# A change to a kernel

A Trainium2 kernel in raw Bass. Each change is traced through the code before it is run; then its result is given, and at the end why.

## The inputs

From the reference program:

~~~python
D_MODEL = 2048
BATCH = 1
SEQ = 256
DEPTH = 2
GRID_W = 64
CTX_LEN = 256
N_MIXERS = 2
N_SSD = (DEPTH + 1) // 2
N_MLA = DEPTH // 2
SSD_EXPAND = 2
D_INNER = SSD_EXPAND * D_MODEL
SSD_HEAD_DIM = 64
SSD_HEADS = D_INNER // SSD_HEAD_DIM
SSD_GROUPS = 8
SSD_STATE = 128
SSD_CONV = 5
SSD_CHUNK = 128
SSD_GN = SSD_GROUPS * SSD_STATE
CONV_CH = D_INNER + 2 * SSD_GN
SSD_IN = 2 * D_INNER + 2 * SSD_GN + 2 * SSD_HEADS
DT_MIN = 1e-3
DT_MAX = 1e-1
MLA_HEADS = 16
Q_RANK = 512
KV_RANK = 512
QK_NOPE = 128
QK_ROPE = 64
V_DIM = 128
MLA_GATE = MLA_HEADS * V_DIM
MLA_IN = Q_RANK + KV_RANK + QK_ROPE + MLA_GATE
ATTN_BLOCK = 128
ROPE_BASE = 10000.0
ALPHA = (2 * DEPTH) ** 0.25
BETA = (8 * DEPTH) ** -0.25
LN_EPS = 1e-5
RMS_EPS = 1e-6
kernel_name = 'hybrid_ssd_mla_deepnorm_prefix'
_drawn_inputs = setup_inputs
def setup_inputs(seed: int = 0) -> dict:
    key = jax.random.key(seed)
    ks = iter(jax.random.split(key, 40))
    def nrm(shape, scale):
        return jax.random.normal(next(ks), shape, jnp.float32) * scale
    def unif(shape, lo, hi):
        return jax.random.uniform(next(ks), shape, jnp.float32, lo, hi)
    dt0 = jnp.exp(unif((N_SSD, 2, SSD_HEADS), math.log(DT_MIN), math.log(DT_MAX)))
    return {
        'x': nrm((BATCH, SEQ, D_MODEL), 1.0),
        'c': nrm((BATCH, D_MODEL), 1.0),
        'ctx': nrm((BATCH, CTX_LEN, D_MODEL), 1.0),
        'c_ctx': nrm((D_MODEL,), 1.0),
        'ada_w': nrm((DEPTH, D_MODEL, 3 * D_MODEL), D_MODEL ** -0.5),
        'ada_b': nrm((DEPTH, 3 * D_MODEL), 0.02),
        'ln_g': 1.0 + nrm((DEPTH, D_MODEL), 0.05),
        'ln_b': nrm((DEPTH, D_MODEL), 0.02),
        'ssd_w_in': nrm((N_SSD, D_MODEL, SSD_IN), D_MODEL ** -0.5),
        'ssd_conv_w': nrm((N_SSD, SSD_CONV, CONV_CH), SSD_CONV ** -0.5),
        'ssd_conv_b': nrm((N_SSD, CONV_CH), 0.02),
        'ssd_dt_bias': dt0 + jnp.log(-jnp.expm1(-dt0)),
        'ssd_a_log': jnp.log(unif((N_SSD, 2, SSD_HEADS), 1.0, 16.0)),
        'ssd_d': 1.0 + nrm((N_SSD, SSD_HEADS), 0.1),
        'ssd_norm_w': 1.0 + nrm((N_SSD, D_INNER), 0.05),
        'ssd_w_out': nrm((N_SSD, D_INNER, D_MODEL), BETA * D_INNER ** -0.5),
        'mla_w_in': nrm((N_MLA, D_MODEL, MLA_IN), D_MODEL ** -0.5),
        'mla_q_norm': 1.0 + nrm((N_MLA, Q_RANK), 0.05),
        'mla_kv_norm': 1.0 + nrm((N_MLA, KV_RANK), 0.05),
        'mla_w_uq': nrm((N_MLA, Q_RANK, MLA_HEADS * (QK_NOPE + QK_ROPE)), Q_RANK ** -0.5),
        'mla_w_ukv': nrm((N_MLA, KV_RANK, MLA_HEADS * (QK_NOPE + V_DIM)), KV_RANK ** -0.5),
        'mla_w_o': nrm((N_MLA, MLA_GATE, D_MODEL), BETA * MLA_GATE ** -0.5),
    }
def setup_inputs(seed=0):
    import zlib
    import numpy as np
    out = dict(_drawn_inputs(seed))
    spreads = {}
    factors = {'ctx': 3.468,
     'ada_b': 5.238,
     'ssd_conv_b': 8.0,
     'ssd_d': 8.0,
     'ssd_norm_w': 5.28,
     'mla_q_norm': 8.0,
     'mla_kv_norm': 8.0}
    for name, (base, spread) in spreads.items():
        noise = np.random.default_rng([zlib.crc32(name.encode()), seed]).standard_normal(out[name].shape)
        drawn = base * np.exp(spread * noise) if base else spread * noise
        out[name] = __import__('jax').numpy.asarray(drawn.astype(out[name].dtype))
    for name, factor in factors.items():
        out[name] = (out[name] * factor).astype(out[name].dtype)
    return out
~~~

## The kernel

This version passes the check below. Parts that the changes do not touch are left out, as marked.

~~~python
from contextlib import ExitStack
import numpy as np
import concourse.bass as bass
from concourse import mybir
F32 = mybir.dt.float32
F32R = mybir.dt.float32r
ALU = mybir.AluOpType
ACT = mybir.ActivationFunctionType
AX = mybir.AxisListType
P = 128
D = 2048
KT = D // P
T = 512
TC = 256
NC = T // P
GROUPS = 8
GT = 4
HG = 8
HD = 64
TAPS = 5
RING = 4
UNIT = 1024
RANK = 512
HEADS = 16
SCALE = (128 + 64) ** -0.5
ALPHA = 4 ** 0.25
LN_EPS = 1e-5
RMS_EPS = 1e-6
DT_UNITS = 2
PROJ_UNITS = 20
WOUT_AT = DT_UNITS + GROUPS * PROJ_UNITS
WOUT_UNITS = 16
EARLY = WOUT_UNITS - 2
EARLY_FROM = 4
MLA_AT = WOUT_AT + 4 * WOUT_UNITS
GATE_UNITS = 32
LATENT_UNITS = 18
HEAD_AT = MLA_AT + GATE_UNITS + LATENT_UNITS
HEAD_UNITS = 7
WO_AT = HEAD_AT + 4 * HEAD_UNITS
WO_UNITS = 8
UNITS = WO_AT + 4 * WO_UNITS
SPLIT_AHEAD = 3
# ... lines 44 to 49 left out
XCM = 4
ADAL = 64
ADA_K = D // GROUPS
ADA_UNITS = 16
ADA_DOTS = 8
CONV_AT = 0
NORM_AT = CONV_AT + GROUPS * 36
ADA0_AT = NORM_AT + 32
ADAL_AT = ADA0_AT + 32
LNG_AT = ADAL_AT + 64
LNB_AT = LNG_AT + 16
QN_AT = LNB_AT + 16
KVN_AT = QN_AT + 4
COND_AT = KVN_AT + 4
PARS = COND_AT + 32
DT_ROW, WST_ROW, ECS_ROW, ETOT_ROW, A_ROW, D_ROW = 0, 8, 16, 24, 32, 40
TAB_ROWS = 41
LINKS_PER_GROUP = 49
STEPS = [(0, 0), (0, 1), (0, 2), (0, 3), (1, 1), (1, 0), (1, 3), (1, 2)]
DIAG = [0, 1, 3, 2]
READS_STATE = [n for n in range(8) if n not in (0, 4)]
MAKES_STATE = [n for n in range(8) if n not in (3, 7)]
SUM_BANK = [3, 6]
SCORE_BANK = [4, 5, 0, 1]
X_BANK = [6, 7, 4, 5]
class Step:
    def __init__(self, eng, sem):
        self.eng, self.sem, self.base, self.n = eng, sem, 0, 0
    def link(self, ins):
        self.n += 1
        ins.then_inc(self.sem, 1)
        self.eng.wait_ge(self.sem, self.base + self.n)
    def enter(self, i, start, per):
        self.base, self.n = i * per + start, 0
    def leave(self, turns, start, per):
        assert self.n == per, f"{self.n} links in a turn"
        self.base, self.n = start + turns * per, 0
def program(nc, hbm):
    with ExitStack() as ctx:
        def sem(name):
            return ctx.enter_context(nc.semaphore(name))
        place = [-(-nc.sbuf_base // 32) * 32]
        def sb(name, shape, dtype=F32):
            t = nc.alloc_sbuf_tensor_at(name, [P] + shape, dtype, offset=place[0])
            place[0] += int(np.prod(shape)) * 4
            place[0] = -(-place[0] // 32) * 32
            assert place[0] <= nc.sbuf_usable_end, (name, place[0])
            return t
# ... lines 98 to 110 left out
        stat = sb("stat", [64])
# ... lines 112 to 127 left out
        xbc = sb("xbc", [6, T])
# ... lines 129 to 154 left out
        r_x = sb("r_x", [2, D])
# ... lines 156 to 190 left out
        rows1 = sb("rows1", [2, D])
        bn_out = sb("bn_out", [2, 24])
        ps = ctx.enter_context(nc.psum_tensor("ps", [P, 8, T], F32))
# ... lines 194 to 200 left out
        hi_ready, lo_ready, w_used = sem("hi_ready"), sem("lo_ready"), sem("w_used")
# ... lines 202 to 213 left out
        conv_done, silu_done = sem("conv_done"), sem("silu_done")
# ... lines 215 to 242 left out
        hq_act, hq_dve = sem("hq_act"), sem("hq_dve")
        qrot_full, qr_ready = sem("qrot_full"), sem("qr_ready")
        s_full, max_ready, p_ready, p_scaled = (
            sem("s_full"), sem("max_ready"), sem("p_ready"), sem("p_scaled"))
        pt_full, pt_ready, o_full, o_taken, ogh_ready, ogl_ready = (
            sem("pt_full"), sem("pt_ready"), sem("o_full"), sem("o_taken"),
            sem("ogh_ready"), sem("ogl_ready"))
        out_taken, rows1_loaded, fvar_ready, froot_ready, out_ready, stored = (
            sem("out_taken"), sem("rows1_loaded"), sem("fvar_ready"), sem("froot_ready"),
            sem("out_ready"), sem("stored"))
        dve_step = sem("dve_step")
# ... lines 254 to 256 left out
            def load_unit(s, slot, first=False):
                if not first:
                    sp.wait_ge(lo_ready, s - RING + 1)
                sp.dma_start(raw[:, slot, :], hbm["stream"][s]).then_inc(raw_loaded[slot], 16)
# ... lines 261 to 290 left out
            def load_ada(g, n):
                for u in (2 * n, 2 * n + 1):
                    if u >= 2:
                        sp.wait_ge(ada_used, g * ADA_UNITS * ADA_DOTS + (u - 1) * ADA_DOTS)
                    elif not isinstance(g, int) or g > 0:
                        sp.wait_ge(ada_used, g * ADA_UNITS * ADA_DOTS + (u - 1) * ADA_DOTS)
                    sp.dma_start(ada[:, u % 2], hbm["ada"][g * ADA_UNITS + u]).then_inc(ada_loaded[u % 2], 16)
            def load_cond(g):
                if not isinstance(g, int) or g > 0:
                    sp.wait_ge(ada_used, g * ADA_UNITS * ADA_DOTS)
                sp.dma_start(condg[:], hbm["cond_groups"][g].to_broadcast([P, 2, ADA_K])).then_inc(condg_loaded, 16)
            def load_group(g):
                for j in range(PROJ_UNITS):
                    load_unit(DT_UNITS + PROJ_UNITS * (g + 1) + j, (DT_UNITS + j) % RING)
                    if j == 6:
                        load_cond(g)
                    if j % 2 == 0 and j >= 8:
                        load_ada(g, j // 2 - 4)
                load_ada(g, 6)
                load_ada(g, 7)
# ... lines 311 to 353 left out
        def _(pool):
            def low(s, slot):
                pool.wait_ge(hi_ready, s + 1)
                nc.gpsimd.tensor_tensor(w_lo[:, slot], raw[:, slot], w_hi[:, slot].bitcast(F32),
                                        ALU.subtract).then_inc(lo_ready, 1)
            def low_u(layer, buffers):
                for k in range(KT):
                    pool.wait_ge(uhi_ready, layer * KT + k + 1)
                    nc.gpsimd.tensor_tensor(u_lo[:, k], buffers[:, k % 2], u_hi[:, k].bitcast(F32),
                                            ALU.subtract).then_inc(u_ready, 1)
            ahead = DT_UNITS + PROJ_UNITS + SPLIT_AHEAD
            for s in range(ahead):
                if s == DT_UNITS:
                    low_u(0, utmp0)
                low(s, s % RING)
            def group(g, proj):
                for j in range(PROJ_UNITS):
                    if 2 <= j < 2 + NC:
                        c = j - 2
                        pool.wait_ge(xtok_ready, g * NC + NC)
                        pool.wait_ge(yt_full, g * GT)
                        pool.wait_ge(slice_ready, g + 1)
                        heads = lambda ap: ap.rearrange("p (h d) -> p h d", h=HG)
                        nc.gpsimd.tensor_tensor(heads(y[:, c]), heads(xtok[:, c]), gt[:, D_ROW, :].unsqueeze(
                            2).to_broadcast([P, HG, HD]), ALU.mult).then_inc(dx_ready, 1)
                    h, odd = divmod(j, 2)
                    if odd and h < 8:
                        c = DIAG[h // 2]
                        pool.wait_ge(slice_ready, g + 1)
                        pool.wait_ge(seg_full, g * 8 + h)
                        for n, a in enumerate((a_hi, a_lo)):
                            for d in range(2):
                                heads = a[:, 2 * c + d, h % 2 * 4:h % 2 * 4 + 4].bitcast(F32)
                                ins = nc.gpsimd.tensor_tensor(
                                    am[:, n, d], tri[:, d].bitcast(F32).unsqueeze(1).to_broadcast([P, 4, P]),
                                    heads.unsqueeze(2).to_broadcast([P, 4, P]), ALU.mult)
                        ins.then_inc(am_ready, 1)
                    if proj:
                        low(g * PROJ_UNITS + (ahead + j), (ahead + j) % RING)
                    elif 0 <= j - EARLY_FROM < EARLY:
                        s = WOUT_AT + SPLIT_AHEAD + j - EARLY_FROM
                        low(s, s % RING)
            pool.wait_ge(consts_ready, 1)
            group(0, True)
            with pool.Fori(1, GROUPS - 1) as i:
                group(i, True)
            group(GROUPS - 1, False)
            at = WOUT_AT + SPLIT_AHEAD + EARLY
            end = MLA_AT + SPLIT_AHEAD
            with pool.Fori(0, (end - at) // RING) as i:
                for q in range(RING):
                    low(i * RING + (at + q), (at + q) % RING)
            for s in range(end - (end - at) % RING, end):
                low(s, s % RING)
            low_u(1, utmp1)
            with pool.Fori(0, (UNITS - end) // RING) as i:
                for q in range(RING):
                    low(i * RING + (end + q), (end + q) % RING)
            for s in range(UNITS - (UNITS - end) % RING, UNITS):
                low(s, s % RING)
        @block.scalar
        def _(act):
            def split_high(s, slot, turn=None, first=False):
                act.wait_ge(raw_loaded[slot], 16 * turn)
                if not first:
                    act.wait_ge(w_used, s - RING + 1)
                nc.scalar.activation(w_hi[:, slot], raw[:, slot], ACT.Copy).then_inc(hi_ready, 1)
            def split_at(base, off, n):
                s = base + off
                split_high(s if n is None else n * RING + s, s % RING,
                           turn=(s // RING + 1) if n is None else n + (s // RING + 1),
                           first=n is None and s < RING)
            act.wait_ge(par_loaded, 16)
            nc.scalar.activation(cond[:], par[:, COND_AT:COND_AT + 32].rearrange("p (k v) -> p k v", v=2),
                                 ACT.Silu).then_inc(cond_ready, 1)
            act.wait_ge(cond_loaded, 16)
            nc.scalar.activation(cond_rows[:], cond_rows[:], ACT.Silu).then_inc(cond_ready, 1)
            for s in range(DT_UNITS):
                split_at(0, s, None)
# ... lines 433 to 451 left out
            def evac_tile(g, t):
                act.wait_ge(w_used, DT_UNITS + PROJ_UNITS * g + 2 * t + 2)
                if not (isinstance(g, int) and g == 0 and t < 2):
                    act.wait_ge(conv_done, 6 * g + t - 1)
                else:
                    act.wait_ge(pads_clear, 1)
                nc.scalar.activation(pad[:, t % 2, :, 2:2 + TC],
                                     ps[:, t % 4].rearrange("p (s n) -> p s n", s=2),
                                     ACT.Copy).then_inc(tile_evac, 1)
                act.wait_ge(tile_evac, 10 * g + t + 1)
                act.wait_ge(taps_ready, g + 1)
                if not (isinstance(g, int) and g == 0):
                    act.wait_ge(silu_done, 6 * g)
                    act.wait_ge(xt_full, NC * g)
                    act.wait_ge(bt_full, g)
                    act.wait_ge(cbs_ready, g)
                nc.scalar.activation(xbc[:, t].rearrange("p (s n) -> p s n", s=2), pad[:, t % 2, :, 0:TC],
                                     ACT.Identity, scale=convg[:, 5 * t:5 * t + 1],
                                     bias=convg[:, 30 + t:31 + t]).then_inc(tap_ready, 1)
            def silu_tiles(g):
                for t in range(6):
                    act.wait_ge(conv_done, 6 * g + t + 1)
                    nc.scalar.activation(xbc[:, t], xbc[:, t], ACT.Silu).then_inc(silu_done, 1)
            def silu_z(g):
                for c in range(NC):
                    act.wait_ge(w_used, DT_UNITS + PROJ_UNITS * (g + 1))
                    nc.scalar.activation(sz[:, c], ps[:, c], ACT.Silu).then_inc(tile_evac, 1)
            for j in range(PROJ_UNITS):
                split_at(DT_UNITS, j + SPLIT_AHEAD, None)
                if j % 2 == 0 and 2 <= j < 14:
                    evac_tile(0, j // 2 - 1)
                if j == 5:
                    act.wait_ge(cs_diff, 1)
                    nc.scalar.activation(tab[:, ECS_ROW:ECS_ROW + 8].rearrange("p r h -> p (r h)"), ps[:, 5], ACT.Exp).then_inc(cs_exp, 1)
                    nc.scalar.activation(tab[:, ETOT_ROW:ETOT_ROW + 8].rearrange("p r h -> p (r h)"), ps[:, 6], ACT.Exp).then_inc(cs_exp, 1)
                    nc.scalar.activation(xw[:], xw[:], ACT.Exp).then_inc(cs_exp, 1)
            silu_tiles(0)
            silu_z(0)
            def y_high(u):
                u = u % WOUT_UNITS
                nc.scalar.activation(yr_hi[:, u % 2], y_all[:, 2 * u:2 * u + 2], ACT.Copy).then_inc(yhi_ready, 1)
            def group(g, proj):
                for j in range(PROJ_UNITS):
                    if not proj and j == EARLY_FROM - 1:
                        act.wait_ge(bt_full, GROUPS)
                        act.wait_ge(cbs_ready, GROUPS)
                        act.wait_ge(y_loaded[0], 16)
                        y_high(0)
                    if not proj and 0 <= j - EARLY_FROM < EARLY:
                        u = j - EARLY_FROM
                        s = WOUT_AT + u + SPLIT_AHEAD
                        split_high(s, s % RING, turn=s // RING + 1)
# ... lines 504 to 506 left out
                    if proj:
                        s = DT_UNITS + PROJ_UNITS + j + SPLIT_AHEAD
                        act.wait_ge(raw_loaded[s % RING], 16 * (s // RING + 1) + g * 16 * (PROJ_UNITS // RING))
                        act.wait_ge(w_used, g * PROJ_UNITS + (s - RING + 1))
                        nc.scalar.activation(w_hi[:, s % RING], raw[:, s % RING], ACT.Copy).then_inc(hi_ready, 1)
                        if j % 2 == 0 and 2 <= j < 14:
# ... lines 513 to 517 left out
                            act.wait_ge(gated, NC * g)
                            nc.scalar.activation(xtok[:, c], ps[:, X_BANK[c]], ACT.Copy).then_inc(xtok_ready, 1)
                    if j == 2:
                        act.wait_ge(bt_full, g + 1)
                        act.wait_ge(st_full, 6 * g)
                        nc.scalar.activation(btok[:].rearrange("p c n -> p (c n)"), ps[:, 6], ACT.Copy).then_inc(btok_ready, 1)
                    if j == 3:
                        act.wait_ge(condg_loaded, 16 * g + 16)
                        nc.scalar.activation(condg[:], condg[:], ACT.Silu).then_inc(condg_ready, 1)
                    if j % 2 == 0 and 2 <= j < 18:
                        h = j // 2 - 1
                        act.wait_ge(seg_full, 8 * g + h + 1)
                        act.wait_ge(yd_full, 8 * g + max(h - 1, 0))
                        nc.scalar.activation(em[:, h % 2].rearrange("p a n -> p (a n)"), ps[:, 4 + h % 2],
                                             ACT.Exp).then_inc(decay_ready, 1)
                    if j in (13, 15, 17, 19):
                        m = (j - 13) // 2
                        c = STEPS[4 + m][1]
                        act.wait_ge(gated, NC * g + m + 1)
                        nc.scalar.activation(sz[:, c], y[:, c], ACT.Square,
                                             accum_out=stat[:, c:c + 1]).then_inc(sq_done, 1)
                act.wait_ge(var_ready, g + 1)
                nc.scalar.activation(stat[:, 8:12], stat[:, 4:8], ACT.Sqrt).then_inc(root_ready, 1)
                if proj:
                    silu_tiles(g + 1)
                    silu_z(g + 1)
                for k in range(GT):
                    act.wait_ge(yt_full, GT * g + k + 1)
                    dst = y_t[:, k] if proj else y_all[:, GT * g + k]
                    nc.scalar.activation(dst, ps[:, 4 + k], ACT.Copy, scale=normg[:, k:k + 1]).then_inc(yt_evac, 1)
                if proj:
                    act.wait_ge(yt_evac, GT * g + GT)
                    act.dma_start(hbm["y"][g], y_t[:]).then_inc(y_spilled, 16)
            group(0, True)
            with act.Fori(1, GROUPS - 1) as i:
                group(i, True)
            group(GROUPS - 1, False)
            act.wait_ge(yt_evac, GT * GROUPS)
            y_high(EARLY)
            for b in range(4):
# ... lines 558 to 568 left out
            act.wait_ge(lnvar_ready, 1)
            nc.scalar.activation(stat[:, 20:24], stat[:, 16:20], ACT.Sqrt).then_inc(lnroot_ready, 1)
            for k in range(KT):
                act.wait_ge(utmp_ready, k + 1)
                nc.scalar.activation(u_hi[:, k], utmp1[:, k % 2], ACT.Copy).then_inc(uhi_ready, 1)
            with act.Fori(0, 4) as i:
                for t in range(4):
                    for half in range(2):
                        s = MLA_AT + 2 * t + half + SPLIT_AHEAD
                        split_high(i * 8 + s, s % RING, turn=i * 2 + (s // RING + 1))
                    act.wait_ge(w_used, i * 8 + (MLA_AT + 2 * t + 2))
                    nc.scalar.activation(gates[:, bass.ds(i * 4 + t, 1), :].rearrange("p a n -> p (a n)"),
                                         ps[:, t, 0:TC], ACT.Silu).then_inc(gt_taken, 1)
            lat = MLA_AT + GATE_UNITS
            for j in range(LATENT_UNITS):
                s = lat + j + SPLIT_AHEAD
                split_high(s, s % RING, turn=s // RING + 1)
                if j % 2 == 1:
                    t = j // 2
                    act.wait_ge(w_used, lat + j + 1)
                    if t == 0:
                        act.wait_ge(x1_ready, 1)
# ... lines 591 to 610 left out
            for b in range(4):
                for j in range(HEAD_UNITS):
                    s = HEAD_AT + b * HEAD_UNITS + j + SPLIT_AHEAD
                    split_high(s, s % RING, turn=s // RING + 1)
                    if j < 2:
                        act.wait_ge(w_used, s - SPLIT_AHEAD + 1)
                        act.wait_ge(s_full, 8 * b)
                        nc.scalar.activation(qn[:, 2 * j:2 * j + 2].rearrange("p a n -> p (a n)"), ps[:, j], ACT.Copy).then_inc(hq_act, 1)
                    if j in (3, 4):
                        act.wait_ge(w_used, s - SPLIT_AHEAD + 1)
                        for n in range(2):
                            nc.scalar.activation(kn[:, 2 * (j - 3) + n], ps[:, 3 + 2 * (j - 3) + n], ACT.Copy).then_inc(hq_act, 1)
                act.wait_ge(w_used, HEAD_AT + HEAD_UNITS * (b + 1))
                act.wait_ge(o_full, 4 * b)
                for n in range(2):
                    nc.scalar.activation(v[:, n], ps[:, n], ACT.Copy).then_inc(hq_act, 1)
                def exp_scores(n):
                    m = 8 * b + n
                    act.wait_ge(max_ready, m + 1)
                    if m >= 2:
                        act.wait_ge(pt_full, m - 1)
                    nc.scalar.activation(prob[:, n % 2], ps[:, SCORE_BANK[n % 4]], ACT.Exp, bias=stat[:, 32 + n:33 + n],
                                         scale=SCALE, accum_out=stat[:, 40 + n:41 + n]).then_inc(p_ready, 1)
                def gated_high(hh):
                    act.wait_ge(o_taken, 4 * b + hh + 1)
                    nc.scalar.activation(og_hi[:, 4 * b + hh], sq[:, hh % 2, 0:TC], ACT.Copy).then_inc(ogh_ready, 1)
# ... lines 637 to 647 left out
            act.wait_ge(fvar_ready, 1)
            nc.scalar.activation(stat[:, 28:30], stat[:, 24:26], ACT.Sqrt).then_inc(froot_ready, 1)
        @block.vector
        def _(dve):
# ... lines 652 to 685 left out
            def modulate(k, dst, src, scale, shift):
                if k >= 2:
                    dve.wait_ge(u_ready, KT + k - 1)
                for s in range(2):
                    ins = vec.tensor_scalar(dst[:, s * TC:s * TC + TC], src[:, s * TC:s * TC + TC],
                                            scale[:, s:s + 1], shift[:, s:s + 1], ALU.mult, ALU.add)
                    if s == 0:
                        link(ins)
                return ins.then_inc(utmp_ready, 1)
# ... lines 695 to 697 left out
            def conv_weights(g_next):
                if isinstance(g_next, int):
                    src = par[:, CONV_AT + 36 * g_next:CONV_AT + 36 * g_next + 36]
                else:
                    src = par[:, bass.ds(g_next * 36 + CONV_AT, 36)]
                if not isinstance(g_next, int) or g_next > 0:
                    dve.wait_ge(tap_ready, 6 * g_next)
                vec.tensor_copy(convg[:], src).then_inc(taps_ready, 1)
                dve.wait_ge(taps_ready, g_next + 1)
# ... lines 707 to 738 left out
            def conv(g, t):
                out = xbc[:, t].rearrange("p (s n) -> p s n", s=2)
                dve.wait_ge(tap_ready, 6 * g + t + 1)
                for j in range(1, TAPS):
                    ins = vec.scalar_tensor_tensor(out=out, in0=pad[:, t % 2, :, j:j + TC],
                                                   scalar=convg[:, 5 * t + j:5 * t + j + 1], in1=out,
                                                   op0=ALU.mult, op1=ALU.add)
                    if j < TAPS - 1:
                        link(ins)
                ins.then_inc(conv_done, 1)
            for t in range(6):
                conv(0, t)
            def y_low(count, u):
                dve.wait_ge(yhi_ready, count)
                u = u % WOUT_UNITS
                vec.tensor_tensor(yr_lo[:, u % 2], y_all[:, 2 * u:2 * u + 2], yr_hi[:, u % 2].bitcast(F32),
                                  ALU.subtract).then_inc(ylo_ready, 1)
            def group(g, proj):
# ... lines 757 to 781 left out
                def state_x(n):
                    d, c = STEPS[n]
                    dve.wait_ge(st_full, 6 * g + len([m for m in MAKES_STATE if m < n]))
                    vec.tensor_tensor(heads(xw[:]), heads(xtok[:, c]), per_head(WST_ROW + 2 * c + d),
                                      ALU.mult).then_inc(xw_ready, 1)
# ... lines 787 to 857 left out
                vec.tensor_scalar(stat[:, 4:8], stat[:, 0:4], 1.0 / T, RMS_EPS, ALU.mult,
                                  ALU.add).then_inc(var_ready, 1)
                dve.wait_ge(root_ready, g + 1)
                link(vec.reciprocal(stat[:, 12:16], stat[:, 8:12]))
# ... lines 862 to 864 left out
                ada_share(7)
                vec.tensor_tensor(modl[:], modl[:], part[:], ALU.add).then_inc(ada_taken, 1)
            group(0, True)
            start = step.base + step.n
# ... lines 869 to 878 left out
            def add_block(block, bank):
                col = bass.ds(block * T, T)
                for c in range(NC):
                    dve.wait_ge(w_used, block * WOUT_UNITS + (WOUT_AT + WOUT_UNITS))
                    link(vec.tensor_tensor(wtmp[:, c % 2], ps[:, bank + c], gate0[:, c // 2, col], ALU.mult))
                    rows = (r_c if c < 2 else r_x)[:, c % 2, col]
                    vec.scalar_tensor_tensor(out=rows, in0=rows, scalar=ALPHA, in1=wtmp[:, c % 2],
                                             op0=ALU.mult, op1=ALU.add).then_inc(wo_taken, 1)
            def block_stats(block):
                for c in range(NC):
                    dve.wait_ge(wo_taken, block * NC + (c + 1))
                    ins = vec.bn_stats(bn[:, c, bass.ds(block * 6, 6)],
                                       (r_c if c < 2 else r_x)[:, c % 2, bass.ds(block * T, T)])
                link(ins)
# ... lines 893 to 913 left out
            def normalise(stats, n, var_sem, root_sem, at):
                for c in range(n):
                    link(vec.bn_aggr(stat[:, 48 + 2 * c:50 + 2 * c], stats[:, c]))
                    ins = vec.tensor_scalar(stat[:, at + c:at + c + 1], stat[:, 49 + 2 * c:50 + 2 * c], LN_EPS, None, ALU.add)
                ins.then_inc(var_sem, 1)
                dve.wait_ge(root_sem, 1)
                link(vec.reciprocal(stat[:, 56:56 + n], stat[:, at + 4:at + 4 + n]))
# ... lines 921 to 923 left out
            for c in range(4):
                vec.tensor_scalar(rows[c], rows[c], stat[:, 48 + 2 * c:49 + 2 * c], stat[:, 56 + c:57 + c],
                                  ALU.subtract, ALU.mult).then_inc(ln_ready, 1)
            link(vec.tensor_scalar(us[:], modl[:, 32:48], 1.0, None, ALU.add))
            link(vec.tensor_tensor(ub[:], us[:], par[:, LNB_AT:LNB_AT + 16].unsqueeze(2).to_broadcast([P, KT, 2]), ALU.mult))
# ... lines 929 to 942 left out
            for m in range(2):
                n = (TC, T)[m]
                dve.wait_ge(sq_used, 4 * m + 4)
                vec.tensor_scalar(rsd[:, m, 0:n], ps[:, SUM_BANK[m], 0:n], 1.0 / RANK, RMS_EPS, ALU.mult,
                                  ALU.add).then_inc(msv_ready, 1)
            for m in range(2):
                n = (TC, T)[m]
# ... lines 950 to 956 left out
                                             op1=ALU.mult).then_inc(cn_ready, 1)
                for t in range(4):
                    hi, lo = ((cq_hi, cq_lo), (ckv_hi, ckv_lo))[m]
                    dve.wait_ge(chi_ready, 4 * m + t + 1)
                    vec.tensor_tensor(lo[:, t], (cq, ckv)[m][:, t], hi[:, t].bitcast(F32),
                                      ALU.subtract).then_inc(clo_ready, 1)
            dve.wait_ge(krot_full, 1)
            dve.wait_ge(trig_loaded, 16)
            vec.tensor_tensor(sq[:, 0, 0:TC], ps[:, 7, 0:TC], trig[:, 1], ALU.mult)
            link(vec.tensor_tensor(kr[:, TC:T], kr[:, TC:T], trig[:, 0], ALU.mult))
            vec.tensor_tensor(kr[:, TC:T], kr[:, TC:T], sq[:, 0, 0:TC], ALU.add).then_inc(kr_ready, 1)
            for b in range(4):
                dve.wait_ge(w_used, HEAD_AT + HEAD_UNITS * b + 3)
                dve.wait_ge(s_full, 8 * b)
                vec.tensor_copy(qr[:].rearrange("p a n -> p (a n)"), ps[:, 2]).then_inc(hq_dve, 1)
                dve.wait_ge(w_used, HEAD_AT + HEAD_UNITS * (b + 1))
                dve.wait_ge(o_full, 4 * b)
                for n in range(2):
                    vec.tensor_copy(v[:, 2 + n], ps[:, 2 + n]).then_inc(hq_dve, 1)
                dve.wait_ge(qrot_full, b + 1)
                dve.wait_ge(hq_dve, 3 * b + 1)
                both = lambda ap: ap.unsqueeze(1).to_broadcast([P, 2, TC])
                vec.tensor_tensor(qrt[:], ps[:, 7].rearrange("p (a n) -> p a n", a=2), both(trig[:, 1]), ALU.mult)
                link(vec.tensor_tensor(qr[:], qr[:], both(trig[:, 0]), ALU.mult))
                vec.tensor_tensor(qr[:], qr[:], qrt[:], ALU.add).then_inc(qr_ready, 1)
                def max_scores(n):
                    m = 8 * b + n
                    dve.wait_ge(s_full, m + 1)
                    link(vec.reduce_max(stat[:, 32 + n:33 + n], ps[:, SCORE_BANK[n % 4]], AX.X))
                    vec.tensor_scalar(stat[:, 32 + n:33 + n], stat[:, 32 + n:33 + n], -SCALE, None,
                                      ALU.mult).then_inc(max_ready, 1)
                def scale_probs(n):
                    m = 8 * b + n
                    dve.wait_ge(p_ready, m + 1)
                    link(vec.reciprocal(stat[:, 40 + n:41 + n], stat[:, 40 + n:41 + n]))
                    vec.tensor_scalar(prob[:, n % 2], prob[:, n % 2], stat[:, 40 + n:41 + n], None,
                                      ALU.mult).then_inc(p_scaled, 1)
                def take_transposed(n):
                    m = 8 * b + n
                    dve.wait_ge(pt_full, m + 1)
                    if n % 2 == 0 and m >= 2:
                        dve.wait_ge(o_full, m // 2)
                    vec.tensor_copy(prob_t[:, :, n % 2 * P:n % 2 * P + P],
                                    ps[:, 6].rearrange("p (k q) -> p k q", k=4)).then_inc(pt_ready, 1)
                def gate_output(hh):
                    hd = 4 * b + hh
                    dve.wait_ge(o_full, hd + 1)
                    if hd >= 2:
                        dve.wait_ge(ogl_ready, hd - 1)
                    vec.tensor_tensor(sq[:, hh % 2, 0:TC], ps[:, 7, 0:TC], gates[:, hd], ALU.mult).then_inc(o_taken, 1)
                    dve.wait_ge(ogh_ready, hd + 1)
                    vec.tensor_tensor(og_lo[:, hd], sq[:, hh % 2, 0:TC], og_hi[:, hd].bitcast(F32),
                                      ALU.subtract).then_inc(ogl_ready, 1)
                max_scores(0)
                for n in range(8):
# ... lines 1012 to 1019 left out
            dve.wait_ge(x1_ready, 1)
            vec.memset(stat[:, 63:64], 0.0).then_inc(out_taken, 4)
            for nb in range(4):
                for c in range(2):
                    dve.wait_ge(w_used, WO_AT + WO_UNITS * (nb + 1))
                    cols = slice(nb * T, nb * T + T)
                    link(vec.tensor_tensor(sq[:, c], ps[:, 2 * (nb % 2) + c], gate1[:, cols], ALU.mult))
                    ins = vec.scalar_tensor_tensor(out=r_x[:, c, cols], in0=r_x[:, c, cols], scalar=ALPHA,
                                                   in1=sq[:, c], op0=ALU.mult, op1=ALU.add)
                    ins.then_inc(out_taken, 1)
                for c in range(2):
                    dve.wait_ge(out_taken, 4 + 2 * nb + c + 1)
                    ins = vec.bn_stats(bn_out[:, c, 6 * nb:6 * nb + 6], r_x[:, c, cols])
                link(ins)
            normalise(bn_out, 2, fvar_ready, froot_ready, 24)
            dve.wait_ge(rows1_loaded, 32)
            for c in range(2):
                link(vec.tensor_scalar(r_x[:, c], r_x[:, c], stat[:, 48 + 2 * c:49 + 2 * c],
                                       stat[:, 56 + c:57 + c], ALU.subtract, ALU.mult))
                link(vec.tensor_tensor(r_x[:, c], r_x[:, c], rows1[:, 0], ALU.mult))
                vec.tensor_tensor(r_x[:, c], r_x[:, c], rows1[:, 1], ALU.add).then_inc(out_ready, 1)
        @block.tensor
        def _(pe):
            mm = nc.tensor.matmul
            def product(out, lhs, rhs, first, last):
                mm(out, lhs[0], rhs[0], start=first, stop=False)
                mm(out, lhs[0], rhs[1], start=False, stop=False)
                return mm(out, lhs[1], rhs[0], start=False, stop=last)
            def weights(slot, cols):
                view = lambda w: w[:, slot].rearrange("p (k n) -> p k n", n=cols)
                return view(w_hi), view(w_lo)
            pe.wait_ge(cond_ready, 1)
            for n in range(ADA0 + 2 * ADA0_LAG):
                if n in ADA0_ON_PE:
                    m = ADA0_ON_PE.index(n)
                    pe.wait_ge(ada0_loaded[n % ADA0_RING], 16 * (n // ADA0_RING + 1))
# ... lines 1056 to 1062 left out
                if n % 2 == 1 and kt >= 0:
# ... lines 1064 to 1071 left out
                    if k == 7:
                        ins.then_inc(w_used, 1)
            def project(g, j):
                pe.wait_ge(lo_ready, PROJ_UNITS * g + (DT_UNITS + j + 1))
# ... lines 1076 to 1088 left out
                else:
# ... lines 1090 to 1093 left out
                    for c in range(NC):
                        for k in range(2):
                            kt = 2 * u + k
                            cols = slice(c * P, c * P + P)
                            ins = product(ps[:, c], (u_hi[:, kt, cols], u_lo[:, kt, cols]),
                                          (w[0][:, k], w[1][:, k]), kt == 0, kt == KT - 1)
                ins.then_inc(w_used, 1)
            for j in range(PROJ_UNITS):
                project(0, j)
# ... lines 1103 to 1111 left out
            def scan(g, j):
                if j == 1:
                    pe.wait_ge(silu_done, 6 * g + 6)
                    for c in range(NC):
                        if c == 0:
# ... lines 1117 to 1222 left out
            with pe.Fori(0, 4) as i:
                for t in range(4):
                    if t == 2:
                        pe.wait_ge(gt_taken, i * 4 + 1)
                    for half in range(2):
# ... lines 1228 to 1230 left out
                        for k in range(8):
# ... lines 1232 to 1234 left out
                            ins = product(ps[:, t, 0:TC], (w[0][:, k], w[1][:, k]),
                                          (u_hi[:, kt, TC:T], u_lo[:, kt, TC:T]), kt == 0, kt == KT - 1)
                        ins.then_inc(w_used, 1)
                pe.wait_ge(gt_taken, i * 4 + 2)
            def sum_squares(t):
                m, q = divmod(t, 4)
                n = (TC, T)[m]
                pe.wait_ge(sq_ready, t + 1)
                mm(ps[:, SUM_BANK[m], 0:n], ones[:], sq[:, t % 2, 0:n], start=(q == 0), stop=(q == 3)).then_inc(sq_used, 1)
# ... lines 1244 to 1249 left out
            for j in range(LATENT_UNITS):
# ... lines 1251 to 1262 left out
                for k in range(8):
                    kt = half * 8 + k
                    ins = product(out, (w[0][:, k], w[1][:, k]), (u_hi[:, kt, lo:T], u_lo[:, kt, lo:T]),
                                  kt == 0, kt == KT - 1)
                ins.then_inc(w_used, 1)
                if half == 1 and t >= 1:
                    sum_squares(t - 1)
# ... lines 1270 to 1272 left out
            for b in range(4):
                at = HEAD_AT + HEAD_UNITS * b
                for j in range(HEAD_UNITS):
                    s = at + j
                    pe.wait_ge(lo_ready, s + 1)
                    if j == 0:
                        pe.wait_ge(clo_ready, 4)
                        pe.wait_ge(hq_act, 8 * b)
                        pe.wait_ge(p_ready, 8 * b)
                        pe.wait_ge(hq_dve, 3 * b)
                        pe.wait_ge(lat_taken, 8)
                    if j == 3:
# ... lines 1285 to 1287 left out
                    if j == 5:
                        pe.wait_ge(hq_act, 8 * b + 4)
                        pe.wait_ge(hq_dve, 3 * b + 1)
                    if j < 5:
                        w = weights(s % RING, 2 * P)
# ... lines 1293 to 1299 left out
                    else:
                        w = weights(s % RING, T)
                        for c in range(NC):
                            cols = slice(c * P, c * P + P)
                            for k in range(2):
                                kt = 2 * (j - 5) + k
                                ins = product(ps[:, c], (ckv_hi[:, kt, cols], ckv_lo[:, kt, cols]),
                                              (w[0][:, k], w[1][:, k]), kt == 0, kt == 3)
                    ins.then_inc(w_used, 1)
                    if j == 4:
                        pe.wait_ge(hq_dve, 3 * b + 1)
                        pe.wait_ge(o_taken, 4 * b)
                        if b == 0:
                            pe.wait_ge(kr_ready, 1)
                        mm(ps[:, 7], rot[:], qr[:].rearrange("p a n -> p (a n)"), start=True,
                           stop=True).then_inc(qrot_full, 1)
                def scores(n):
                    hh, qt = divmod(n, 2)
                    if n == 0:
                        pe.wait_ge(hq_act, 8 * b + 6)
                        pe.wait_ge(qr_ready, b + 1)
                        pe.wait_ge(hq_act, 8 * b + 8)
                    if n >= 4:
                        pe.wait_ge(p_ready, 8 * b + n - 3)
                    q = slice(qt * P, qt * P + P)
                    half = slice(64 * (hh % 2), 64 * (hh % 2) + 64)
                    mm(ps[:, SCORE_BANK[n % 4]], qn[:, hh, q], kn[:, hh], start=True, stop=False)
                    mm(ps[:, SCORE_BANK[n % 4]], qr[half, hh // 2, q], kr[half, :], start=False, stop=True).then_inc(s_full, 1)
                def transpose_probs(n):
                    pe.wait_ge(p_scaled, 8 * b + n + 1)
                    pe.wait_ge(pt_ready, 8 * b + n)
                    for c in range(NC):
                        ins = nc.tensor.transpose(ps[:, 6, c * P:c * P + P], prob[:, n % 2, c * P:c * P + P], ident[:])
                    ins.then_inc(pt_full, 1)
                def head_output(hh):
                    pe.wait_ge(pt_ready, 8 * b + 2 * hh + 2)
                    pe.wait_ge(o_taken, 4 * b + hh)
                    pe.wait_ge(hq_act, 8 * b + 8)
                    pe.wait_ge(hq_dve, 3 * b + 3)
                    for c in range(NC):
                        ins = mm(ps[:, 7, 0:TC], v[:, c, hh * P:hh * P + P], prob_t[:, c], start=(c == 0), stop=(c == 3))
                    ins.then_inc(o_full, 1)
                scores(0)
                scores(1)
# ... lines 1344 to 1350 left out
            with pe.Fori(0, 2) as i:
                for b in range(2):
                    pe.wait_ge(out_taken, i * 4 + (2 * b + 2))
                    for u in range(WO_UNITS):
# ... lines 1355 to 1357 left out
                        for c in range(2):
                            cols = slice(c * P, c * P + P)
                            for k in range(2):
                                kt = 2 * u + k
                                ins = product(ps[:, 2 * b + c], (og_hi[:, kt, cols], og_lo[:, kt, cols]),
                                              (w[0][:, k], w[1][:, k]), kt == 0, kt == KT - 1)
                        ins.then_inc(w_used, 1)
def _constants():
    eye = np.eye(P, dtype=np.float32)
# ... lines 1367 to 1382 left out
def _stationary(w, cols, k_per_unit):
    k, n = w.shape
    w = w.reshape(k // (P * k_per_unit), k_per_unit, P, n // cols, cols)
    return w.transpose(3, 0, 2, 1, 4).reshape(-1, P, k_per_unit * cols)
def _layout(inp):
    def a(name):
        return np.asarray(inp[name])
# ... lines 1390 to 1421 left out
    def tiles(vec):
        return vec.reshape(-1, P).T
# ... lines 1424 to 1445 left out
def kernel(**inputs):
    import concourse.bacc as bacc
    from concourse.bass_utils import run_bass_kernel_spmd
    nc = bacc.Bacc("TRN2", target_bir_lowering=False, num_devices=1)
    arrays = {f"in_{k}": np.ascontiguousarray(v) for k, v in _layout(inputs).items()}
    hbm = {k[3:]: nc.dram_tensor(k, v.shape, F32, kind="ExternalInput").ap() for k, v in arrays.items()}
    hbm["y"] = nc.dram_tensor("inner_rows", (GROUPS, P, GT, T), F32, kind="Internal").ap()
    hbm["out"] = nc.dram_tensor("out", (1, TC, D), F32, kind="ExternalOutput").ap()
    program(nc, hbm)
    r = run_bass_kernel_spmd(nc, [arrays], core_ids=[0])
    return r.results[0]["out"]
~~~

## The check

Each version is built for the chip and then run in the instruction-level simulator with its race detector on. The run must end, and the outputs must be finite and agree with the reference within bounds. A version can fail by a data race, a semaphore race, a deadlock, NaN or inf, wrong values, a read of memory that it has not written, or a refusal by the build. The simulator fills memory that was never written with NaN and refuses most reads of bytes that still belong to an earlier tile.

## Change 1, to the kernel above

~~~diff
--- before.py
+++ after.py
@@ -468,10 +468,9 @@
                 nc.scalar.activation(xbc[:, t].rearrange("p (s n) -> p s n", s=2), pad[:, t % 2, :, 0:TC],
                                      ACT.Identity, scale=convg[:, 5 * t:5 * t + 1],
                                      bias=convg[:, 30 + t:31 + t]).then_inc(tap_ready, 1)
-            def silu_tiles(g):
-                for t in range(6):
-                    act.wait_ge(conv_done, 6 * g + t + 1)
-                    nc.scalar.activation(xbc[:, t], xbc[:, t], ACT.Silu).then_inc(silu_done, 1)
+            def silu_tile(g, t):
+                act.wait_ge(conv_done, 6 * g + t + 1)
+                nc.scalar.activation(xbc[:, t], xbc[:, t], ACT.Silu).then_inc(silu_done, 1)
             def silu_z(g):
                 for c in range(NC):
                     act.wait_ge(w_used, DT_UNITS + PROJ_UNITS * (g + 1))
@@ -485,7 +484,8 @@
                     nc.scalar.activation(tab[:, ECS_ROW:ECS_ROW + 8].rearrange("p r h -> p (r h)"), ps[:, 5], ACT.Exp).then_inc(cs_exp, 1)
                     nc.scalar.activation(tab[:, ETOT_ROW:ETOT_ROW + 8].rearrange("p r h -> p (r h)"), ps[:, 6], ACT.Exp).then_inc(cs_exp, 1)
                     nc.scalar.activation(xw[:], xw[:], ACT.Exp).then_inc(cs_exp, 1)
-            silu_tiles(0)
+            for t in range(6):
+                silu_tile(0, t)
             silu_z(0)
             def y_high(u):
                 u = u % WOUT_UNITS
@@ -530,6 +530,8 @@
                         act.wait_ge(yd_full, 8 * g + max(h - 1, 0))
                         nc.scalar.activation(em[:, h % 2].rearrange("p a n -> p (a n)"), ps[:, 4 + h % 2],
                                              ACT.Exp).then_inc(decay_ready, 1)
+                    if proj and j % 2 == 0 and j >= 8:
+                        silu_tile(g + 1, j // 2 - 4)
                     if j in (13, 15, 17, 19):
                         m = (j - 13) // 2
                         c = STEPS[4 + m][1]
@@ -539,7 +541,6 @@
                 act.wait_ge(var_ready, g + 1)
                 nc.scalar.activation(stat[:, 8:12], stat[:, 4:8], ACT.Sqrt).then_inc(root_ready, 1)
                 if proj:
-                    silu_tiles(g + 1)
                     silu_z(g + 1)
                 for k in range(GT):
                     act.wait_ge(yt_full, GT * g + k + 1)
@@ -969,16 +970,16 @@
                 dve.wait_ge(w_used, HEAD_AT + HEAD_UNITS * b + 3)
                 dve.wait_ge(s_full, 8 * b)
                 vec.tensor_copy(qr[:].rearrange("p a n -> p (a n)"), ps[:, 2]).then_inc(hq_dve, 1)
-                dve.wait_ge(w_used, HEAD_AT + HEAD_UNITS * (b + 1))
-                dve.wait_ge(o_full, 4 * b)
-                for n in range(2):
-                    vec.tensor_copy(v[:, 2 + n], ps[:, 2 + n]).then_inc(hq_dve, 1)
                 dve.wait_ge(qrot_full, b + 1)
                 dve.wait_ge(hq_dve, 3 * b + 1)
                 both = lambda ap: ap.unsqueeze(1).to_broadcast([P, 2, TC])
                 vec.tensor_tensor(qrt[:], ps[:, 7].rearrange("p (a n) -> p a n", a=2), both(trig[:, 1]), ALU.mult)
                 link(vec.tensor_tensor(qr[:], qr[:], both(trig[:, 0]), ALU.mult))
                 vec.tensor_tensor(qr[:], qr[:], qrt[:], ALU.add).then_inc(qr_ready, 1)
+                dve.wait_ge(w_used, HEAD_AT + HEAD_UNITS * (b + 1))
+                dve.wait_ge(o_full, 4 * b)
+                for n in range(2):
+                    vec.tensor_copy(v[:, 2 + n], ps[:, 2 + n]).then_inc(hq_dve, 1)
                 def max_scores(n):
                     m = 8 * b + n
                     dve.wait_ge(s_full, m + 1)
@@ -1034,10 +1035,10 @@
             normalise(bn_out, 2, fvar_ready, froot_ready, 24)
             dve.wait_ge(rows1_loaded, 32)
             for c in range(2):
-                link(vec.tensor_scalar(r_x[:, c], r_x[:, c], stat[:, 48 + 2 * c:49 + 2 * c],
-                                       stat[:, 56 + c:57 + c], ALU.subtract, ALU.mult))
-                link(vec.tensor_tensor(r_x[:, c], r_x[:, c], rows1[:, 0], ALU.mult))
-                vec.tensor_tensor(r_x[:, c], r_x[:, c], rows1[:, 1], ALU.add).then_inc(out_ready, 1)
+                link(vec.scalar_tensor_tensor(out=r_x[:, c], in0=r_x[:, c], scalar=stat[:, 48 + 2 * c:49 + 2 * c],
+                                              in1=rows1[:, 0], op0=ALU.subtract, op1=ALU.mult))
+                vec.scalar_tensor_tensor(out=r_x[:, c], in0=r_x[:, c], scalar=stat[:, 56 + c:57 + c],
+                                         in1=rows1[:, 1], op0=ALU.mult, op1=ALU.add).then_inc(out_ready, 1)
         @block.tensor
         def _(pe):
             mm = nc.tensor.matmul
@@ -1317,8 +1318,9 @@
                     hh, qt = divmod(n, 2)
                     if n == 0:
                         pe.wait_ge(hq_act, 8 * b + 6)
+                    if n == 2:
+                        pe.wait_ge(hq_act, 8 * b + 8)
                         pe.wait_ge(qr_ready, b + 1)
-                        pe.wait_ge(hq_act, 8 * b + 8)
                     if n >= 4:
                         pe.wait_ge(p_ready, 8 * b + n - 3)
                     q = slice(qt * P, qt * P + P)
~~~

### Trace

1. The diff by hunk.
- ACT: `silu_tiles(g)` becomes `silu_tile(g, t)`; `xbc`, `conv_done`, `silu_done`.
- ACT prologue: six `silu_tile(0, t)` calls, the same sequence.
- ACT `group`: `silu_tile(g + 1, j // 2 - 4)` at even j from 8 to 18 when `proj` holds; the later `silu_tiles(g + 1)` call goes.
- DVE head loop: the two `v[:, 2 + n]` copies, with waits on `w_used` and `o_full`, go below the rotation of `qr`; banks 2, 3 and 7, `hq_dve`, `qr_ready`.
- DVE tail: three instructions over `r_x` become two `scalar_tensor_tensor`.
- PE `scores`: the waits on `qr_ready, b + 1` and `hq_act, 8 * b + 8` move from n == 0 to n == 2.

2. Prologue and indices. For t = 0..5 the prologue waits for `conv_done` 1..6, as before. In a group, j = 8, 10, 12, 14, 16, 18 gives t = 0..5, so six increments per group remain. Group 0 raises `silu_done` from 6 to 12, and group 6 from 42 to 48. Group 7 has `proj` False and adds none. `scan` waits for `6 * g + 6`, which is 48 at g = 7. The totals agree.

3. Does an early Silu overwrite `xbc` that PE still reads? The first write of the next group's tile is the Identity activation in `evac_tile`, which waits for `silu_done`, `xt_full`, `bt_full` and `cbs_ready`. Its call for group g + 1 is in a partly omitted part of `group`. Silu on tile t waits for `conv_done, 6 * (g + 1) + t + 1`, and `conv` itself waits for `tap_ready` of that tile. Silu therefore follows the Identity write and all four DVE taps on that tile, and the Identity write is where the old readers have to be finished.

4. Can the early Silu stop ACT for ever? At j = 8 it needs one conv of the new group. `evac_tile` with t = 2 already needs that count, and with t = 5 it needs four. The new demands are convs 5 and 6, at j = 16 and 18, ahead of the `var_ready` wait and the Sqrt. Whether DVE issues those convs before `dve.wait_ge(root_ready, g + 1)` is decided in the omitted body of DVE `group`. The printed lines show no cycle, and this stays open as a small risk.

5. DVE move, b = 0. The `qr` copy raises `hq_dve` to 1. PE issues the `rot` matmul after unit j = 4, waiting for `hq_dve, 3 * b + 1`, and raises `qrot_full` to 1. DVE then rotates `qr`, and only afterwards waits for `w_used, HEAD_AT + 7` and copies `v`. PE units 5 and 6 wait for `hq_act` 4 and `hq_dve` 1, neither of which depends on the `v` copies. No cycle arises.
For b = 3 the counts are `hq_dve` 10 for `qr` and 12 for `v`. `head_output` waits for `hq_dve, 3 * b + 3`, which is 12. The moved copies therefore remain ordered before the reads of `v`.

6. Do the moved `v` copies meet PE in a bank? They read banks 2 and 3. `SCORE_BANK` is 4, 5, 0, 1, transposes use bank 6 and head outputs bank 7. The next head block waits for `hq_dve, 3 * b` before unit 0. Banks 2 and 3 are not written in between, so this closes.

7. Scores and banks. `hq_act` gains 2 for `qn`, 4 for `kn` and 2 for `v`, which is 8 per block. n = 0 and 1 write banks 4 and 5, which held `kn` outputs; `hq_act, 8 * b + 6` covers their evacuation. n = 2 and 3 write banks 0 and 1, read by ACT's `v` copies; `hq_act, 8 * b + 8` at n = 2 covers those. The bank side of the relaxed wait holds.

8. Scores and `qr`. The n = 0 call still executes `mm(ps[:, SCORE_BANK[n % 4]], qr[half, hh // 2, q], kr[half, :], ...)`. With hh = 0 and qt = 0 it reads `qr` partitions 0..63, block 0, columns 0..127. n = 1 reads columns 128..255. DVE writes all of these in `link(vec.tensor_tensor(qr[:], qr[:], both(trig[:, 0]), ALU.mult))` and in the add that carries `qr_ready`. Is there another edge from those writes to PE?

9. Waits on PE between the `rot` matmul and `scores(0)`, b = 0:
- `lo_ready` for units 5 and 6. Pool increments it after `hi_ready`; ACT's `split_high` waits for `raw_loaded` and `w_used`. No wait on the rotation is in that chain.
- `hq_act` 4 and 6, from ACT's evacuations, which wait for `w_used`, `s_full` and, for `v`, `o_full`.
- `hq_dve` 1, carried by the `qr` copy that precedes the rotation.
- `dve_step`, raised by `link`, is waited on by DVE alone.
None follows the multiply or the add. The omitted lines in the j == 3 branch and in the j < 5 matmuls come before the `rot` matmul, or share its branch, and the rotation needs `qrot_full` from that matmul. They cannot already have waited for this block's rotation. The omitted lines after `scores(1)` are too late for both reads.

10. Is queue order a substitute? The two sides are different engines. The Trainium skill's architecture page says the engines run in parallel and synchronise only through semaphores, and that unsynchronised access to the same memory is a hazard. Units 5 and 6 issue 48 matmuls, so DVE will probably finish first in time, which would keep the values right. That margin is duration, not an order. With `qr_ready` awaited first at n = 2, the reads at n = 0 and 1 and both DVE writes are unordered in every block b = 0..3.

11. Final normalisation. The first instruction gives (x − mean) · `rows1[:, 0]`, and the second multiplies by the reciprocal root in `stat[:, 56 + c]` and adds `rows1[:, 1]`. Algebraically this is the old result. `link` separates the two in-place passes, `dve.wait_ge(rows1_loaded, 32)` covers the rows, and all operands are fp32 in SBUF at the full partition span. `out_ready` still gains 2.

12. Ranking. The missing edge on `qr` for `scores(0)` and `scores(1)` exists on every schedule, starting at b = 0. A stall from the earlier Silu in ACT's `group` would be met sooner, but nothing printed produces it. The forecast is a data race on SBUF tensor `qr`, DVE's rotation writes against PE's first score matmuls.

Verdict before the run: it fails with a data race (chance of passing: 4 in 100).

### Result

The version failed with a data race.

~~~text
RaceCondition: Single-core race (core 0)
READ(qr_118) without proper synchronization with prior op WRITE(qr_118) which is DVE instruction #2513, but this READ is only synchronized with DVE instructions through #2510.
Prior Instruction I-5941 : DVE TensorTensor wait:S[dve_step]>=503 out=[dt.float32@qr_118_set:[[512, 128], [1, 512]]] in=[dt.float32@qr_118_set:[[512, 128], [1, 512]], dt.float32@qrt_119_set:[[512, 128], [1, 512]]] op=AluOpType.add  update:S[qr_ready]++1
Current Instruction I-10973 :  PE Matmult out=[dt.float32@ps_set+2048:[[4096, 128], [1, 512]]] in=[dt.float32@kr_106_set:[[512, 64], [1, 512]], dt.float32@qr_118_set:[[512, 64], [1, 128]]] start_tensor_calc=False stop_tensor_calc=True tile_size=(64, 128) tile_position=(0, 0)  update:S[s_full]++1
~~~

## Trying a fix

Steps 8 to 10 found it: DVE #2513 is the add carrying `qr_ready`; PE, synchronised only through #2510, the `qr` copy, reads columns 0..127 into bank 4, so n == 0. `scores(0)` needs the `qr_ready` wait; `hq_act, 8 * b + 8` can stay at n == 2.

~~~diff
--- before.py
+++ after.py
@@ -1319,7 +1319,7 @@
                     if n == 0:
                         pe.wait_ge(hq_act, 8 * b + 6)
+                        pe.wait_ge(qr_ready, b + 1)
                     if n == 2:
                         pe.wait_ge(hq_act, 8 * b + 8)
-                        pe.wait_ge(qr_ready, b + 1)
                     if n >= 4:
                         pe.wait_ge(p_ready, 8 * b + n - 3)
~~~

With `qr_ready, b + 1` awaited at n == 0, every score matmul of a block follows the rotation's add. DVE raises it after `qrot_full`, which PE signals before `scores(0)`, so no cycle arises. Banks 0 and 1 keep their `hq_act` wait at n == 2. What remains is whatever lies behind the stop: head blocks with the moved `v` copies, and the shortened final normalisation. Their printed waits and counts hold, so the risk is small. Chance of passing: 93 in 100.

The patched version passed the check.

The run confirms that the missing edge on `qr` was the fault the check stopped on; the patched version was not run on a chip. The patch cures it with one completion wait and adds no order beyond the original's. It gives up the overlap of `scores(0)` and `scores(1)` with the rotation, and keeps `hq_act, 8 * b + 8` at n == 2. The other hunks passed together with it; no run tested one alone.

## Why change 1 failed

The rule is the check's own: a read must be synchronised with the prior write by another engine. In the original kernel `pe.wait_ge(qr_ready, b + 1)` at `n == 0` protected these same reads, and the add that raises it waits on `dve_step` for the multiply. A chip is exposed too: the Trainium skill's architecture page calls unsynchronised concurrent access a real hazard. Whether DVE would in fact finish late is not run.

The trace in hindsight. The cause given is the real one, and steps 8 and 9 decided it. Recounting confirms six Silu increments per group, `hq_act` 8 and `hq_dve` 3 per head block, and 48 matmuls in units 5 and 6.

Steps 3 and 4 leaned on left-out lines in `group`, and step 9 placed left-out PE lines by position. The patched version keeps the early Silu, the moved `v` copies and the shorter normalisation and passes, so step 4's stall and step 11's algebra are settled for the simulator; on a chip they are not run.

To carry over. When a semaphore wait is moved to a later call of a helper, list every buffer and bank that the earlier calls still read or write. Check that the last write by another engine to whatever they read, and the last read or write by another engine of whatever they write, is still ordered before them, directly or through a chain of waits. Here the bank waits were rightly split while the operand `qr` lost its only edge.
